# A change to a kernel

A Trainium2 kernel in raw Bass for eight cores. Each change is traced through the code before it is run; then its result is given, and at the end why.

## The inputs

From the reference program:

~~~python
D_MODEL = 1024
BATCH = 8
SEQ = 2048
DEPTH = 2
MLSTM_HEADS = 4
MLSTM_HEAD_DIM = 256
MLSTM_WIDTH = MLSTM_HEADS * MLSTM_HEAD_DIM
MLSTM_CHUNK = 128
CONV_WIDTH = 4
POOL_WINDOWS = (2, 4, 8, 16)
POOL_GROUPS = 4
POOL_GROUP_DIM = 128
POOL_WIDTH = POOL_GROUPS * POOL_GROUP_DIM
N_BRANCH = 2
SPLIT_POINTS = (
    MLSTM_WIDTH,
    2 * MLSTM_WIDTH,
    3 * MLSTM_WIDTH,
    4 * MLSTM_WIDTH,
    4 * MLSTM_WIDTH + MLSTM_HEADS,
    4 * MLSTM_WIDTH + 2 * MLSTM_HEADS,
    4 * MLSTM_WIDTH + 2 * MLSTM_HEADS + POOL_WIDTH,
)
N_IN = 4 * MLSTM_WIDTH + 2 * MLSTM_HEADS + POOL_WIDTH + N_BRANCH * D_MODEL
D_FF_DENSE = 2816
N_EXPERTS = 8
TOP_K = 2
D_FF_EXPERT = 3584
N_DENSE = (DEPTH + 1) // 2
N_MOE = DEPTH // 2
EPS = 1e-6
kernel_name = "hybrid_mlstm_pool_moe_adaln"
def setup_inputs(seed: int = 0) -> dict:
    key = jax.random.key(seed)
    ks = jax.random.split(key, 32)
    f32 = jnp.float32
    D, W, H, P = D_MODEL, MLSTM_WIDTH, MLSTM_HEADS, POOL_WIDTH
    nrm = lambda kk, shape, fan_in: jax.random.normal(kk, shape, f32) * (fan_in ** -0.5)
    noise = lambda kk, shape, s: s * jax.random.normal(kk, shape, f32)
    return {
        "x": jax.random.normal(ks[0], (BATCH, SEQ, D), f32),
        "c": jax.random.normal(ks[1], (BATCH, D), f32),
        "norm_mix": 1.0 + noise(ks[2], (DEPTH, D), 0.05),
        "norm_ffn": 1.0 + noise(ks[3], (DEPTH, D), 0.05),
        "w_ada": 0.5 * nrm(ks[4], (DEPTH, D, 6 * D), D),
        "b_ada": noise(ks[5], (DEPTH, 6 * D), 0.02),
        "w_in": nrm(ks[6], (DEPTH, D, N_IN), D),
        "conv_w": nrm(ks[7], (DEPTH, CONV_WIDTH, 2 * W), CONV_WIDTH),
        "i_bias": noise(ks[8], (DEPTH, H), 0.1),
        "f_bias": jnp.linspace(3.0, 6.0, H, dtype=f32)[None, :] + noise(ks[9], (DEPTH, H), 0.1),
        "head_gain": 1.0 + noise(ks[10], (DEPTH, W), 0.05),
        "pool_w": nrm(ks[11], (DEPTH, POOL_GROUPS, POOL_GROUP_DIM, POOL_GROUP_DIM), POOL_GROUP_DIM),
        "pool_scale": 1.0 + noise(ks[12], (DEPTH, P), 0.05),
        "proj_a": nrm(ks[13], (DEPTH, W, D), W),
        "proj_b": nrm(ks[14], (DEPTH, P, D), P),
        "w_out": nrm(ks[15], (DEPTH, D, D), D),
        "ffn_w_gate": nrm(ks[16], (N_DENSE, D, D_FF_DENSE), D),
        "ffn_w_up": nrm(ks[17], (N_DENSE, D, D_FF_DENSE), D),
        "ffn_w_down": nrm(ks[18], (N_DENSE, D_FF_DENSE, D), D_FF_DENSE),
        "router_w": nrm(ks[19], (N_MOE, D, N_EXPERTS), D),
        "router_b": noise(ks[20], (N_MOE, N_EXPERTS), 0.01),
        "moe_w_gate": nrm(ks[21], (N_MOE, N_EXPERTS, D, D_FF_EXPERT), D),
        "moe_w_up": nrm(ks[22], (N_MOE, N_EXPERTS, D, D_FF_EXPERT), D),
        "moe_w_down": nrm(ks[23], (N_MOE, N_EXPERTS, D_FF_EXPERT, D), D_FF_EXPERT),
        "final_norm": 1.0 + noise(ks[24], (D,), 0.05),
    }
~~~

## The kernel

This version passes the check below. Parts that the changes do not touch are left out, as marked.

~~~python
import numpy as np
import heapq
from contextlib import ExitStack
import concourse.bacc as bacc
import concourse.bass as bass
import bass_rust
import concourse.mybir as mybir
from concourse.bass_utils import run_bass_kernel_spmd
F32 = mybir.dt.float32
BF16 = mybir.dt.bfloat16
I32 = mybir.dt.int32
U32 = mybir.dt.uint32
# ... lines 13 to 15 left out
PE, ACT, DVE, POOL, SP = "pe", "act", "dve", "pool", "sp"
# ... lines 17 to 21 left out
DMA_LAT = 2.0
# ... lines 23 to 33 left out
class Prog:
# ... lines 35 to 66 left out
    def spans(ap):
# ... lines 68 to 80 left out
        run = esz
        outer = []
        for s, n in free:
            s *= esz
            if s <= run:
                run = s * (n - 1) + run
# ... lines 87 to 93 left out
        if total > 64:
            lo, hi = off, off + run + sum(s * (n - 1) for s, n in outer)
            outer = []
            run = hi - lo
# ... lines 98 to 105 left out
    def add(self, eng, fn, outs=(), ins=(), dur=0.2, rd=(), wr=(), chan=None, nbytes=0, tbl=None,
            seq=False, prio=None, inc=16):
# ... lines 108 to 174 left out
        before = [p.idx for p in self.ops if p.eng == eng]
# ... lines 176 to 193 left out
    def schedule(self, reorder=True, window=100000):
# ... lines 195 to 266 left out
        while done < n:
# ... lines 268 to 327 left out
                tbl = TABLES[o.tbl][0]
                d += 1.3
            busy[e] += d
            te[e] = st + d
# ... lines 332 to 338 stand in the diff
            start(o, end)
            for g in o.groups:
                if not g.left:
                    for x in ENGS:
                        if wake[x] is None:
                            wake[x] = te[x]
            self.order[e].append(o)
            self.trace.append((e, st, te[e], o.fin, i))
# ... lines 347 to 359 left out
    def prepare(self, stack):
# ... lines 361 to 380 left out
        esem = {e: stack.enter_context(nc.semaphore(self.tag + "s_" + e)) for e in ENGS if tot[e]}
        csem = {c: stack.enter_context(nc.semaphore(self.tag + "d_%d" % i)) for i, c in enumerate(chans)}
# ... lines 383 to 438 left out
    def emit(self, stack):
        block = stack.enter_context(self.nc.Block())
        def make(e):
            def run(eng):
                self.body(e, eng)
                if e == SP:
                    self.wait_all(eng, {c: v for c, v in self.chans.items()
                                        if self.seen[SP].get(("d", c), 0) < v})
# ... lines 447 to 449 left out
D, T, NP, TB, NCH = 1024, 2048, 4, 512, 4
# ... lines 451 to 454 left out
NCONST = 480
def make_consts():
    c = np.zeros((128, NCONST), np.float32)
    c[:, C_ID:C_ID + 128] = np.eye(128, dtype=np.float32)
    s = np.arange(128)[:, None]
    t = np.arange(128)[None, :]
    c[:, C_MASK:C_MASK + 128] = np.where(s > t, np.float32(1e30), np.float32(0.0))
    c[:, C_UT:C_UT + 128] = np.where(s < t, np.float32(1.0), np.float32(0.0))
    for g, win in enumerate((2, 4, 8, 16)):
        tt = np.arange(16)
        c[:, C_INVC + g * 16:C_INVC + (g + 1) * 16] = (1.0 / np.minimum(tt + 1, win)).astype(np.float32)[None, :]
    c[:, C_EI:C_EI + 8] = (np.arange(8) - 8).astype(np.float32)[None, :]
    c[:, C_EB:C_EB + 8] = (np.arange(8) * 1024).astype(np.float32)[None, :]
    c[:, C_MISC:C_MISC + 4] = -0.5
    c[:, C_MISC + 4] = 1024.0 * EPS
    c[:, C_MISC + 5] = -np.log(64.0)
# ... lines 471 to 476 stand in the diff
    out = []
    for win in (2, 4, 8, 16):
        out.append(np.where((s <= t) & (t - s < win), 1.0 / win, 0.0) - (s == t))
    for win in (2, 4, 8, 16):
        out.append(np.where(t16 + 128 - s < win, 1.0 / win, 0.0))
    first = [np.where((s <= t16) & (t16 - s < win), 1.0 / np.minimum(t16 + 1, win), 0.0) - (s == t16)
             for win in (2, 4, 8, 16)]
    hi = [np.asarray(np.asarray(f, dtype=np.float32).view(np.uint32) & 0xFFFF0000, dtype=np.uint32).view(np.float32)
          for f in first]
    out += hi
    out += [f - h for f, h in zip(first, hi)]
    return np.ascontiguousarray(np.concatenate(out, axis=1), dtype=np.float32)
def build(nc, layers=(0, 1), reorder=True):
    st = ExitStack()
    P = Prog(nc)
    def dram(name, shape, kind="ExternalInput", dt=F32):
        return nc.dram_tensor(name, list(shape), dt, kind=kind).ap()
# ... lines 494 to 514 stand in the diff
    wga_d = dram("wga", [2, 2, 128, 4096])
    wgb_d = dram("wgb", [2, 2, 128, 4096])
    wpa_d = dram("wpa", [2, 2, 128, 4096])
    wpb_d = dram("wpb", [2, 128, 4096])
# ... lines 519 to 525 stand in the diff
    con_d = nc.inline_tensor(make_consts(), name="conconst").ap()
    scrM = scratch("scrM", [2, NP, 2, 4, TB])
    scrS = scratch("scrS", [2, NP, 4])
    xs1 = scratch("xs1", [NP, 128, 4096])
    xs2 = scratch("xs2", [NP, 128, 4096])
    h2s = scratch("h2s", [NP, 128, 4096], BF16)
    XRW = scratch("xrw", [T, D])
    XS = scratch("xsort", [16384, D], BF16)
    YS = scratch("ysort", [8192, D])
    YO = scratch("yover", [8192, D])
    NW = 53200
    BIG = st.enter_context(nc.sbuf_tensor("BIG", [128, NW], F32))
    PS = st.enter_context(nc.psum_tensor("PS", [128, 4096], F32))
    P.ps = PS
    class Mem:
        def __init__(self, off, end):
            self.off, self.end = off, end
        def take(self, nbytes):
            o = self.off
            self.off = (o + nbytes + 63) // 64 * 64
            assert self.off <= self.end, ("sbuf", o, nbytes, self.end)
            return o
    def view(off, n, dt=F32):
        if dt == BF16:
            return BIG[:, off // 4:off // 4 + (n + 1) // 2].bitcast(BF16)[:, 0:n]
        v = BIG[:, off // 4:off // 4 + n]
        return v if dt == F32 else v.bitcast(dt)
    def new(mem, n, dt=F32):
        return view(mem.take(n * ESZ[dt]), n, dt)
# ... lines 555 to 564 left out
    def mm(out, pairs, first=True, last=True, dyn=None, dkey=None, w=None, after=None):
        pairs = list(pairs)
        n = w or cols(out)
        dur = len(pairs) * max(n / 2.37e3, 0.025)
        def fn(e):
            o_ = R(out) if dyn is None else R(out).shape_from_register(e.shape_register(dyn))
            ins = None
            for i, (l, r) in enumerate(pairs):
                r_ = r if dyn is None else r.shape_from_register(e.shape_register(dyn))
                ins = e.matmul(o_, lhsT=l, rhs=r_, start=(first and i == 0), stop=(last and i == len(pairs) - 1))
            return ins
        o = P.add(PE, fn, [out], [a for lr in pairs for a in lr], dur, rd=[dkey] if dkey else ())
        if after is not None:
            o.deps.setdefault(after.idx, False)
        return o
# ... lines 580 to 589 left out
    def act(out, in_, func, bias=0.0, scale=1.0, accum=None, dyn=None, dkey=None, w=None):
        n = w or cols(out)
        dur = 0.115 + n / 1.2e3 + (0.05 if not isinstance(bias, float) else 0) + (0.05 if not isinstance(scale, float) else 0)
        ins_ = [in_] + [a for a in (bias, scale) if not isinstance(a, float)]
        outs = [out] + ([accum] if accum is not None else [])
        def fn(e):
            o_, i_ = R(out), R(in_)
            if dyn is not None:
                o_ = o_.shape_from_register(e.shape_register(dyn))
                i_ = i_.shape_from_register(e.shape_register(dyn))
            kw = {} if accum is None else {"accum_out": accum}
            return e.activation(out=o_, in_=i_, func=func, bias=bias, scale=scale, **kw)
        return P.add(ACT, fn, outs, ins_, dur, tbl=TBL.get(func), rd=[dkey] if dkey else ())
# ... lines 603 to 607 left out
    def tt(eng, out, a, b, op, rate=1):
        dur = 1.35 if op == ALU.pow else ddur(eng, out, [a, b], rate)
        return P.add(eng, lambda e: e.tensor_tensor(out=R(out), in0=R(a), in1=R(b), op=op), [out], [a, b], dur)
# ... lines 611 to 617 left out
    def stt(out, a, s, b, op0, op1):
        ins_ = [a, b] + ([] if isinstance(s, (int, float)) else [s])
        return P.add(DVE, lambda e: e.scalar_tensor_tensor(out=R(out), in0=R(a), scalar=s, in1=R(b), op0=op0, op1=op1),
                     [out], ins_, ddur(DVE, out, ins_, 1))
    def cp(eng, out, in_, rate=1):
        if eng == ACT:
            return act(out, in_, AF.Identity)
        return P.add(eng, lambda e: e.tensor_copy(out=R(out), in_=R(in_)), [out], [in_], ddur(eng, out, [in_], rate))
# ... lines 626 to 633 left out
    def memset(eng, ap, val):
        return P.add(eng, lambda e: e.memset(ap, val), [ap], [], ddur(eng, ap, [ap], 1))
# ... lines 636 to 645 left out
    def dma(eng, out, in_, ch, rd=(), wr=(), cond=None, dkey=None, prio=None):
        def fn(e):
            if cond is None:
                return e.dma_start(out=out, in_=in_)
            reg, least = cond()
            def both(sem):
                with e.If_lt(reg, least):
                    e.sem_inc(sem, 16)
                with e.Else():
                    e.dma_start(out=out, in_=in_).then_inc(sem, 16)
            return both
        rd = list(rd) + ([dkey] if dkey else [])
        return P.add(eng, fn, [out], [in_], 0.55 if eng == POOL else 0.3, rd=rd, wr=wr, chan=ch,
                     nbytes=max(nbytes(out), nbytes(in_)), prio=prio)
    mem = Mem(0, NW * 4)
    CON = new(mem, NCONST)
    IDB = new(mem, 128, BF16)
    ONB = new(mem, 128, BF16)
# ... lines 664 to 682 stand in the diff
    SEL = new(mem, 32, BF16)
    CUM = new(mem, 8, BF16)
    IDXA, IDXB = new(mem, 16, I32), new(mem, 16, I32)
    IDOA, IDOB = new(mem, 16, I32), new(mem, 16, I32)
    FLG = new(mem, 1, I32)
    WA, WB = new(mem, 16), new(mem, 16)
    CNF = new(mem, 8)
    CNI = new(mem, 8, I32)
    SSQ, RSD, NHALF = new(mem, 16), new(mem, 16), CON[:, C_MISC:C_MISC + 4]
    NRING = 5
    RING = [mem.take(8192) for _ in range(NRING)]
    XPo = mem.take(32768)
    XP = view(XPo, 4096)
    H2 = view(XPo + 16384, 4096, BF16)
    HATB = view(XPo + 24576, 1024, BF16)
    XROW = view(XPo + 26624, 1024)
    M0 = mem.off
    M1 = NW * 4
    mm_ = Mem(M0, M1)
    HP = [new(mm_, 4096, BF16) for _ in range(2)]
    NG = mm_.take(10240)
    SQ = [view(NG + 8192 + i * 1024, 512, BF16) for i in range(2)]
    RR = view(NG, 512)
    NT = [view(NG + 2048 * (1 + i), 512) for i in range(2)]
    ROW = [view(NG + 2048 * i, 512) for i in range(5)]
    GCOL = [new(mm_, 64) for _ in range(2)]
# ... lines 709 to 715 stand in the diff
    QT = [new(mm_, 1024, BF16) for _ in range(2)]
    KT = [new(mm_, 1024, BF16) for _ in range(2)]
    QW = new(mm_, 1024, BF16)
    KTM = [new(mm_, 1024, BF16) for _ in range(2)]
    VTM = [new(mm_, 1024, BF16) for _ in range(2)]
# ... lines 721 to 739 stand in the diff
    HAT = new(mm_, 4096, BF16)
    MG = new(mm_, 4096, BF16)
    HBT = new(mm_, 2048, BF16)
    M2 = new(mm_, 512, BF16)
# ... lines 744 to 751 stand in the diff
        s = nring[0] % NRING
        nring[0] += 1
        v = view(RING[s], n, BF16)
        dma(POOL, v, src, ("w", s))
        return v
    def pbank(dt=F32, cands=range(8)):
        v = P.psum(cands)
        return v if dt == F32 else v.bitcast(dt)
    def run(g):
        for _ in g:
            pass
# ... lines 763 to 768 left out
                x[0] += 1
            except StopIteration:
                live.remove(x)
    def chain(*gens):
# ... lines 773 to 791 stand in the diff
            wv = k3(wload(wada_d[l, b]), 8)
            for jj in range(4):
                mm(pt[:, jj:jj + 1], [(wv[:, kc, jj * 128:(jj + 1) * 128], CACT[:, kc:kc + 1]) for kc in range(8)])
            tt(DVE, MOD[l][:, 4 * b:4 * b + 4], pt[:, 0:4], BA[:, l * 48 + 4 * b:l * 48 + 4 * b + 4], ALU.add)
            yield
    def derive1(l):
        ts(DVE, A1[l], MOD[l][:, 8:16], 1.0, ALU.add, 32.0, ALU.mult)
        tt(DVE, A1[l], A1[l], NM[:, l * 8:l * 8 + 8], ALU.mult)
        ts(DVE, HGH[l], HG[:, l * 8:l * 8 + 8], 0.5, ALU.mult)
    def derive2(l):
        ts(DVE, G1H[l], MOD[l][:, 16:24], 0.5, ALU.mult)
        ts(DVE, A2[l], MOD[l][:, 32:40], 1.0, ALU.add, 32.0, ALU.mult)
        tt(DVE, A2[l], A2[l], NF[:, l * 8:l * 8 + 8], ALU.mult)
    def norm(x3, A, sh, dst3):
        pt = pbank()
        for kc in range(8):
            act(SQ[kc % 2], x3[:, kc, :], AF.Square)
            mm(pt, [(ONB, SQ[kc % 2])], kc == 0, kc == 7)
            if kc % 2:
                yield
        act(RR, pt, AF.Ln, bias=CON[:, C_MISC + 4:C_MISC + 5])
        act(RR, RR, AF.Exp, scale=-0.5)
        for kc in range(8):
            stt(NT[kc % 2], x3[:, kc, :], A[:, kc:kc + 1], RR, ALU.mult, ALU.mult)
            act(dst3[:, kc, :], NT[kc % 2], AF.Identity, bias=sh[:, kc:kc + 1])
            if kc % 2:
                yield
# ... lines 819 to 824 stand in the diff
        mm(pif[0:36, :], [(wf[:, kc, :], hp[:, kc, :]) for kc in range(8)])
        pi, pf = pif[0:4, :], pif[32:36, :]
        rA, rB, rC, rD, rE = [r[0:4, :] for r in ROW]
        sm = SM[0:4, :]
        nbt, gmx, mloc, btot, mnext, mprev, d1, sold = [sm[:, i:i + 1] for i in range(8)]
        mcar = MCAR[0:4, :]
        if p == 0:
            memset(DVE, mcar, 0.0)
        act(rB, pf, AF.Exp, bias=NFB[32:36, l:l + 1], scale=-1.0)
        ts(DVE, rA, pi, IB[0:4, l:l + 1], ALU.add)
        act(rB, rB, AF.Ln, bias=CON[0:4, C_MISC + 6:C_MISC + 7])
        scan(rC, ones4, rB, 0.0, ALU.mult, ALU.add)
        tt(DVE, rA, rA, rC, ALU.add)
        scan(rD, zero4, rA, NEG, ALU.add, ALU.max)
        cp(DVE, nbt, rC[:, TB - 1:TB])
        cp(DVE, gmx, rD[:, TB - 1:TB])
        tt(DVE, mloc, gmx, nbt, ALU.subtract)
        ts(DVE, btot, nbt, -1.0, ALU.mult)
        tt(DVE, mnext, btot, mcar, ALU.add)
        tt(DVE, mnext, mnext, mloc, ALU.max)
        cp(DVE, mprev, mcar)
        cp(DVE, mcar, mnext)
        tt(DVE, d1, btot, mnext, ALU.subtract)
        tt(DVE, sold, d1, mprev, ALU.add)
# ... lines 849 to 854 stand in the diff
        tt(DVE, rC, rC, rD, ALU.subtract)
        act(rC, rC, AF.Exp, scale=2.0)
        act(rE, rA, AF.Exp, bias=d1)
        pg = pbank()
        pg3 = pg[:, 0:48].rearrange("p (a b) -> p a b", b=4)
        rows = [rA, rE, rC]
        tr([pg3[:, q * 4 + c, :] for q in range(3) for c in range(NCH)],
           [rows[q][:, c * 128:(c + 1) * 128] for q in range(3) for c in range(NCH)], ident[0:4, 0:4])
        cp(DVE, GCOL[p % 2][:, 0:48], pg[:, 0:48])
        dma(SP, scrS[l, p:p + 1, :].rearrange("o h -> h o"), sold, ("g", 2), wr=[("so", l, p)])
        dma(SP, SOLDB[p % 2], scrS[l, p:p + 1, :].partition_broadcast(128), ("g", 3), rd=[("so", l, p)])
    WJ = [512, 384, 256, 128]
    DOFF = [0, 512, 896, 1152]
    def proj_head(l, p, h):
# ... lines 869 to 897 stand in the diff
        tr([px[:, c * 256 + fc * 128:c * 256 + (fc + 1) * 128] for fc in range(2) for c in range(NCH)],
           [kt[:, fc, c * 128:(c + 1) * 128] for fc in range(2) for c in range(NCH)], IDB)
        act(KTM[b], px, AF.Identity)
        for c in range(NCH):
# ... lines 902 to 908 stand in the diff
        b = (p * 4 + h) % 2
        qt, kt = k3(QT[b], 2), k3(KT[b], 2)
        ktm, vtm, og = k3(KTM[b], NCH), k3(VTM[b], NCH), k3(OG[b], NCH)
        vw, hatm = k3(VW, NCH), k3(HATM, NCH)
# ... lines 913 to 916 left out
        mb = MB[h % 2]
        dma(SP, mb, scrM[l, p, 0, h:h + 1, :].partition_broadcast(128), ("mb", h % 2), rd=[("m", l, p)])
        if p > 0:
            dma(SP, WIB, scrM[l, p, 1, h:h + 1, :].partition_broadcast(128), ("wib", 0), rd=[("wi", l, p)])
            tt(POOL, k3(QW, 2), qt, WIB.unsqueeze(1).to_broadcast([128, 2, TB]), ALU.mult)
        SB = [pbank() for _ in range(3)]
# ... lines 923 to 936 left out
        for kc in range(2):
            mm(px[:, kc * 256:(kc + 1) * 256], [(ktm[:, c, kc * 128:(kc + 1) * 128], vw[:, c, :]) for c in range(NCH)])
        pn = pbank()
        for kc in range(2):
# ... lines 941 to 977 left out
        for fc in range(2):
# ... lines 979 to 982 left out
    def merge_a(l, p):
        hp, mg = k3(HP[p % 2], 8), k3(MG, 8)
# ... lines 985 to 998 left out
    def pool_branch(l, p):
        hp, hbt = k3(HP[p % 2], 8), k3(HBT, 4)
        wu = k3(wload(wu_d[l]), 8)
        bd = lambda g, c, n: BAND[:, (512, 576, 640)[c] + g * 16:(512, 576, 640)[c] + g * 16 + n]
        for c in range(NCH):
            pt = pbank()
            mm(pt, [(hp[:, kc, c * 128:(c + 1) * 128], wu[:, kc, :]) for kc in range(8)])
            cp((ACT, DVE)[c % 2], UTM[(4 * p + c) % 5], pt)
            yield
        for g in range(4):
            pt = pbank()
            gs = slice(g * 128, (g + 1) * 128)
            for c in range(NCH):
                u = UTM[(4 * p + c) % 5][:, gs]
                lo = c * 128
                if p == 0 and c == 0:
                    mm(pt[:, 0:16], [(u, bd(g, 1, 16)), (u, bd(g, 2, 16))])
                    mm(pt[:, 16:128], [(u, BAND[:, g * 128 + 16:(g + 1) * 128])])
                else:
                    mm(pt[:, lo:lo + 128], [(u, BAND[:, gs])], True, False)
                    mm(pt[:, lo:lo + 16], [(UTM[(4 * p + c - 1) % 5][:, gs], bd(g, 0, 16))], False, True)
            act(PLD[g % 2], pt, AF.Identity)
            p2 = pbank()
            mm(p2, [(PWB[l].rearrange("p (g c) -> p g c", g=4)[:, g, :], PLD[g % 2])])
            ts(DVE, hbt[:, g, :], p2, PSC[:, l * 4 + g:l * 4 + g + 1], ALU.mult)
            yield
    def merge_b(l, p):
        hp, hbt, mg = k3(HP[p % 2], 8), k3(HBT, 4), k3(MG, 8)
# ... lines 1027 to 1040 left out
    def xsrc(l, p):
        return (x_d, []) if l == 0 else (xs2, [("x2", p, k) for k in range(8)])
    def load_x(l, p):
        src, key = xsrc(l, p)
        dma(SP, XP, src[p], ("xp", 0), rd=key)
    def w_out(l, p):
        mg, xp = k3(MG, 8), k3(XP, 8)
        load_x(l, p)
        for grp in range(2):
            wv = k3(wload(wo_d[l, grp]), 8)
            for d_ in range(4):
                dc = grp * 4 + d_
                pt = pbank()
                mm(pt, [(wv[:, kc, d_ * 128:(d_ + 1) * 128], mg[:, kc, :]) for kc in range(8)])
                stt(xp[:, dc, :], pt, G1H[l][:, dc:dc + 1], xp[:, dc, :], ALU.mult, ALU.add)
                yield
        if l == 0:
# ... lines 1058 to 1078 stand in the diff
                    if p:
                        work.append((merge_a(l, p - 1), 16))
                elif h == 1:
                    if p > 1:
                        work.append((post(p - 2), 12))
                    if p:
                        work.append((merge_b(l, p - 1), 8))
# ... lines 1086 to 1110 stand in the diff
    Ao = fm.take(57344)
    AFF = [view(Ao + f * 2048, 1024, BF16) for f in range(28)]
    SPo = fm.off
    YT = [view(XPo + i * 4096, 1024) for i in range(8)]
    dmem = Mem(FBASE, M1)
    DHS0 = dmem.take(16384)
    DAFF = [new(dmem, 1024, BF16) for _ in range(22)]
# ... lines 1118 to 1124 stand in the diff
        for i in range(16):
            o_ = XS[i * 512:(i + 1) * 512, :].rearrange("(j p) d -> p j d", p=128)
            dma(SP, o_, ZT.unsqueeze(1).to_broadcast([128, 4, 1024]), ("z", i % 2), wr=[("z", i)])
    PAIRS = [(0, 1), (2, 3), (4, 5)]
    def ppair():
        return P.psum(PAIRS, "pair").rearrange("p (q t) -> p q t", q=2)
    def gate_up(blk_src, nblk, hs, aff, sgs, dyn=None):
        for i in range(nblk):
            wv = wload(blk_src(i)).rearrange("p (g k f) -> p g k f", g=2, k=8)
            for f2 in range(2):
# ... lines 1135 to 1137 left out
                for g, pt in ((0, pg), (1, pu)):
                    for q in range(2):
                        mm(pt[:, q, :], [(wv[:, g, kc, fs], hs[:, q, kc, :]) for kc in range(8)],
# ... lines 1141 to 1145 left out
    def down_dc(wv, nf, aff, dyn=None, split=True):
        pt = ppair()
        for q in range(2):
            cut = nf - 4 if (split and q == 0) else nf
            a3 = [k3(aff[f], 2) for f in range(nf)]
            mm(pt[:, q, :], [(wv[:, f, :], a3[f][:, q, :]) for f in range(cut)], True, cut == nf,
               **(dyn["pe"] if dyn else {}))
            if cut < nf:
                mm(pt[:, q, :], [(wv[:, f, :], a3[f][:, q, :]) for f in range(cut, nf)], False, True,
                   **(dyn["pe"] if dyn else {}))
        return pt
    def dense(l):
        for hf in range(2):
            hs = DHS[hf]
            for q in range(2):
                dma(SP, hs[:, q, :, :], h2s[2 * hf + q].rearrange("p (k t) -> p k t", k=8), ("dh", q),
                    rd=[("h2", 2 * hf + q)])
            for i in gate_up(lambda i: dgu_d[i], 11, hs, DAFF, DSG):
# ... lines 1164 to 1170 stand in the diff
                ps_ = slice(2 * hf, 2 * hf + 2)
                dsl = slice(dc * 512, (dc + 1) * 512)
                xv = k3(xs, 2)
                dma(SP, xv, xs1[ps_, :, dsl].rearrange("q p t -> p q t"), ("dx", dc % 3),
                    rd=[("x1", 2 * hf), ("x1", 2 * hf + 1)])
                pt = down_dc(wv, 22, DAFF, split=dc == 0)
                stt(xv, pt, MOD[l][:, 40 + dc:41 + dc], xv, ALU.mult, ALU.add)
                dma(SP, xs2[ps_, :, dsl].rearrange("q p t -> p q t"), xv, ("dy", dc % 3),
                    wr=[("x2", 2 * hf, dc), ("x2", 2 * hf + 1, dc)])
    r3 = lambda a: a.rearrange("p (t e) -> p t e", e=8)
    def route(l, p):
        hp, xp = k3(H2, 8), k3(XP, 8)
# ... lines 1183 to 1185 left out
        rw = RWB.rearrange("p (k n) -> p k n", k=8)
# ... lines 1187 to 1275 left out
        P.add(POOL, fn, [], [], 0.1, wr=[("reg", "pool")], seq=True)
# ... lines 1277 to 1312 left out
        P.add(PE, pe, [], [cn], 0.6, rd=[("reg", "pe")], wr=[("shp", q)], seq=True)
        P.add(ACT, ac, [], [cn], 0.6, rd=[("reg", "act")], wr=[("sha", q)], seq=True)
# ... lines 1315 to 1320 left out
    def load_rows(e_, k):
        q, j = k // 4, k % 4
        xr = XR[k % 4]
        r0 = e_ * 1024 + q * 512 + j * 128
        keys = [("xs", t, n) for t in range(16) for n in "ab"]
        dma(SP, xr, XS[r0:r0 + 128, :], ("xl", k % 4), rd=keys, dkey=("cond",) if j else None,
            cond=(lambda: (REG["sp"]["w%d" % e_], 128 * j + 1)) if j else None)
        px = pbank(BF16, (6, 7))
        tr([px[:, kc * 128:(kc + 1) * 128] for kc in range(8)],
           [xr[:, kc * 128:(kc + 1) * 128] for kc in range(8)], IDB)
        dst = HS[e_ % 2][:, q, :, j * 128:(j + 1) * 128]
        src = px.rearrange("p (k t) -> p k t", k=8)
        cp(DVE if k % 2 else ACT, dst, src)
    def y_rows(e_, g, k):
        q, j = k // 4, k % 4
# ... lines 1336 to 1345 stand in the diff
        ht = new(om, 1024, BF16)
        ws = [new(om, 4096, BF16) for _ in range(2)]
        sg = new(om, 128)
        af = new(om, 28 * 128, BF16)
        yt = new(om, 1024)
        K = {}
        ht3, af3, yt3 = k3(ht, 8), k3(af, 28), k3(yt, 8)
# ... lines 1353 to 1355 left out
        def wl(src, n):
            v = ws[nw[0] % 2][:, 0:n]
            row(lambda e: e.dma_start(out=v, in_=src(K[POOL][0])), [v], [], ("ow", nw[0] % 2), 0, POOL)
# ... lines 1359 to 1385 left out
    def overflow_fences(l):
# ... lines 1387 to 1396 left out
        rel = {e: st.enter_context(nc.semaphore("o_rel_" + e)) for e in ENGS if e != SP}
        def meet(e, eng, work=None):
# ... lines 1399 to 1440 left out
    def moe(l):
# ... lines 1442 to 1447 left out
        for e_ in range(NEXP):
# ... lines 1449 to 1458 left out
            for dc in range(8):
                wv = wload(mdn_d[e_, dc], 3584).rearrange("p (f d) -> p f d", f=28)
                pt = down_dc(wv, 28, AFF, dyn, split=dc == 0)
# ... lines 1462 to 1469 left out
    def gather(t, nm, dst):
        ia = (IDXA if nm == "a" else IDXB)[:, t:t + 1].bitcast(U32)
        io = (IDOA if nm == "a" else IDOB)[:, t:t + 1].bitcast(U32)
        src = YS[0:7168, :] if nm == "a" else YS
        ks = [k for k in YK if nm == "b" or k[1] < NEXP - 1]
        def fn(e):
# ... lines 1476 to 1478 left out
            with e.Else():
                og = REG["og"]
                og[1] += 16
                e.indirect_dma_start(out=dst, out_offset=None, in_=YO,
                                     in_offset=bass.IndirectOffsetOnAxis(ap=io, axis=0),
                                     bounds_check=r["bmb"], oob_is_err=False).then_inc(og[0], 16)
                e.wait_ge(og[0], og[1])
            return e.indirect_dma_start(out=dst, out_offset=None, in_=src,
# ... lines 1487 to 1495 stand in the diff
            x_, a_, b_ = [view(HSo[0] + (t % 7) * 12288 + i * 4096, 1024) for i in range(3)]
            dma(SP, x_, XRW[t * 128:(t + 1) * 128, :], ("cz", t % 4), rd=[("xr", t, 0), ("xr", t, 1)])
            gather(t, "a", a_)
            stt(x_, a_, WA[:, t:t + 1], x_, ALU.mult, ALU.add)
            gather(t, "b", b_)
            stt(x_, b_, WB[:, t:t + 1], x_, ALU.mult, ALU.add)
            ss = SSQ[:, t:t + 1]
            act(JK, x_, AF.Square, accum=ss)
            ts(DVE, ss, ss, 1.0 / 1024.0, ALU.mult, EPS, ALU.add)
# ... lines 1505 to 1516 stand in the diff
    def rest_ada():
        yield from ada(0, [10, 11])
        derive2(0)
    aside = {(0, 0): ada(0, [4, 5]), (0, 1): ada(0, [6, 7]), (0, 2): ada(0, [8, 9]), (0, 3): rest_ada()}
    for i in range(6):
        aside[(1 + i // 2, 2 + i % 2)] = ada(1, [2 * i, 2 * i + 1])
# ... lines 1523 to 1532 stand in the diff
    P.schedule(reorder)
    P.prepare(st)
    P.emit(st)
    build.prog = P
    return st
def kernel(x, c, norm_mix, norm_ffn, w_ada, b_ada, w_in, conv_w, i_bias, f_bias, head_gain,
           pool_w, pool_scale, proj_a, proj_b, w_out, ffn_w_gate, ffn_w_up, ffn_w_down,
           router_w, router_b, moe_w_gate, moe_w_up, moe_w_down, final_norm):
    f = lambda a: np.ascontiguousarray(np.asarray(a, dtype=np.float32))
    ca = np.ascontiguousarray
    x, c, w_in = f(x), f(c), f(w_in)
    nc = bacc.Bacc("TRN2", target_bir_lowering=False)
    st = build(nc)
    def col(v):
        v = f(v)
        return v.reshape(-1, 128).T
    def blocks(w, width=512):
        k, n = w.shape
        return ca(w.reshape(k // 128, 128, n // width, width).transpose(2, 1, 0, 3).reshape(n // width, 128, -1))
    def gu(g, u):
        d, n = g.shape
        gg = g.reshape(8, 128, n // 256, 256).transpose(2, 1, 0, 3)
        uu = u.reshape(8, 128, n // 256, 256).transpose(2, 1, 0, 3)
        return np.stack([gg, uu], axis=2).reshape(n // 256, 128, 4096)
    def dn(w):
        n, d = w.shape
        return w.reshape(n // 128, 128, 8, 128).transpose(2, 1, 0, 3).reshape(8, 128, -1)
    L2 = range(2)
    w_ada, proj_a, proj_b, w_out = f(w_ada), f(proj_a), f(proj_b), f(w_out)
    conv_w, pool_w = f(conv_w), f(pool_w)
    wqk = np.stack([np.stack([blocks(np.concatenate([w_in[l][:, h * 256:(h + 1) * 256],
                                                     w_in[l][:, 1024 + h * 256:1024 + (h + 1) * 256]], axis=1))[0]
                              for h in range(4)]) for l in L2])
    wvo = np.stack([np.stack([blocks(np.concatenate([w_in[l][:, 2048 + h * 256:2048 + (h + 1) * 256],
                                                     w_in[l][:, 3072 + h * 256:3072 + (h + 1) * 256]], axis=1))[0]
# ... lines 1568 to 1586 stand in the diff
        wgb=np.stack([blocks(w_in[l][:, 5640:6664]) for l in L2]),
        wpa=np.stack([blocks(proj_a[l]) for l in L2]),
        wpb=np.stack([blocks(proj_b[l], 1024)[0] for l in L2]),
# ... lines 1590 to 1604 stand in the diff
    res = run_bass_kernel_spmd(nc, in_maps, core_ids=list(range(8)))
    out = np.stack([np.ascontiguousarray(res.results[b]["out"]) for b in range(8)], axis=0)
    return out.astype(np.float32)
~~~

## The check

Each version is built for the chip and then run in the instruction-level simulator with its race detector on. The run must end, and the outputs must be finite and agree with the reference within bounds. A version can fail by a data race, a semaphore race, a deadlock, NaN or inf, wrong values, a read of memory that it has not written, or a refusal by the build. The simulator fills memory that was never written with NaN and refuses most reads of bytes that still belong to an earlier tile. The race detector takes semaphore waits and drains, with what follows from them, as order. Queue order serves between TensorE's matmuls and transposes, except in the row-tile case below; on another engine it does not order a compute instruction's write after an earlier compute instruction's read, whatever the distance. It also counts as data races, when nothing orders them, two engines on one PSUM bank and 32-partition quadrant, reads included; two matmuls from different row tiles of one tiling mode into one bank and quadrant; and two Pool instructions in which different Q7 cores both read or both write the same 16 partitions, the cores being counted from each operand's start partition. A wait on an engine's compute instruction covers its earlier compute instructions. Most reads of SBUF or PSUM bytes last written under another tensor's name are refused, padding included.

## Change 1, to the kernel above

~~~diff
--- before.py
+++ after.py
@@ -332,7 +332,7 @@
             if o.chan is not None:
                 s2 = max(te[e], dma_free[e == POOL])
                 dma_free[e == POOL] = s2 + o.nbytes / DMA_RATE
-                o.fin = dma_free[e == POOL] + DMA_LAT
+                o.fin = dma_free[e == POOL] + (DMA_LAT if e == POOL else 4.0)
             else:
                 o.fin = te[e]
             end = max(end, o.fin)
@@ -471,6 +471,7 @@
     c[:, C_MISC + 6] = 1.0
     return c
 NBAND = 4 * (128 + 16 + 16 + 16)
+NSMALL = 300
 def make_band():
     s, t = np.arange(128)[:, None], np.arange(128)[None, :]
     t16 = t[:, 0:16]
@@ -494,21 +495,11 @@
     def scratch(name, shape, dt=F32):
         return nc.dram_tensor(name, list(shape), dt).ap()
     x_d = dram("x4", [NP, 128, 4096])
-    c_d = dram("cT", [128, 8])
-    nm_d = dram("nmix", [128, 16])
-    bd_d = dram("band", [128, NBAND])
-    nf_d = dram("nffn", [128, 16])
-    ba_d = dram("bada", [128, 96])
-    cw_d = dram("cw", [128, 128])
-    ps_d = dram("psc", [128, 8])
-    hg_d = dram("hgain", [128, 16])
+    sm_d = dram("smalls", [128, NSMALL])
     fn_d = dram("fnorm", [1, D])
-    ib_d = dram("ibias", [4, 2])
-    fb_d = dram("fbias", [4, 2])
-    rb_d = dram("rb", [1, 8])
+    swa_d = dram("swa", [128, 640])
+    swb_d = dram("swb", [128, NBAND + 1024])
     wada_d = dram("wada", [2, 12, 128, 4096])
-    wif_d = dram("wif", [2, 128, 288])
-    pw_d = dram("poolw", [2, 128, 512])
     wqk_d = dram("wqk", [2, 4, 128, 4096])
     wvo_d = dram("wvo", [2, 4, 128, 4096])
     wu_d = dram("wu", [2, 128, 4096])
@@ -519,7 +510,6 @@
     wo_d = dram("wo", [2, 2, 128, 4096])
     dgu_d = dram("dgu", [11, 128, 4096])
     ddn_d = dram("ddn", [8, 128, 2816])
-    rw_d = dram("routerw", [128, 64])
     mgu_d = dram("mgu", [NEXP, 14, 128, 4096])
     mdn_d = dram("mdn", [NEXP, 8, 128, 3584])
     out_d = dram("out", [T, D], kind="ExternalOutput")
@@ -664,19 +654,19 @@
     UTB = new(mem, 128, BF16)
     ident = CON[:, C_ID:C_ID + 128]
     mask = CON[:, C_MASK:C_MASK + 128]
-    CTF, CACT = new(mem, 8), new(mem, 8, BF16)
-    NM, NF, BA, CW, PSC, HG = (new(mem, n) for n in (16, 16, 96, 128, 8, 16))
-    IB, FB = new(mem, 2), new(mem, 2)
-    RB = new(mem, 8)
+    SML = new(mem, NSMALL)
+    cuts = np.cumsum([0, 8, 16, 16, 96, 128, 8, 16, 2, 2, 8])
+    CTF, NM, NF, BA, CW, PSC, HG, IB, FB, RB = [SML[:, int(a):int(b)] for a, b in zip(cuts, cuts[1:])]
+    CACT = new(mem, 8, BF16)
     MOD = [new(mem, 48) for _ in range(2)]
     A1, G1H = [new(mem, 8) for _ in range(2)], [new(mem, 8) for _ in range(2)]
     A2 = [new(mem, 8) for _ in range(2)]
     HGH = [new(mem, 8) for _ in range(2)]
     NFB = new(mem, 2)
-    BAND = new(mem, NBAND, BF16)
-    WIF = [new(mem, 288, BF16) for _ in range(2)]
-    PWB = [new(mem, 512, BF16) for _ in range(2)]
-    RWB = new(mem, 64, BF16)
+    SWA = new(mem, 640, BF16)
+    WIF, RWB = [SWA[:, 0:288], SWA[:, 288:576]], SWA[:, 576:640]
+    SWB = new(mem, NBAND + 1024, BF16)
+    BAND, PWB = SWB[:, 0:NBAND], [SWB[:, NBAND + i * 512:NBAND + (i + 1) * 512] for i in range(2)]
     RTS = {n: new(mem, 32) for n in ("lg", "m", "o1", "o2", "l2", "row", "s1", "s2")}
     RTI = {n: new(mem, 32, I32) for n in ("pos", "par", "half")}
     RT4 = {n: new(mem, 4) for n in ("m1", "m2", "i1", "i2", "ia", "d", "w1", "w2", "c", "ra", "rs")}
@@ -709,7 +699,8 @@
     SOLDB = [new(mm_, 4) for _ in range(2)]
     SM = new(mm_, 16)
     SMALL = new(mm_, 32)
-    QTAIL = new(mm_, 64, BF16)
+    TAIL, CTAIL, CTMP = [new(mm_, 48) for _ in range(3)]
+    MB = [new(mm_, 512) for _ in range(2)]
     MCAR = new(mm_, 1)
     WHB = new(mm_, 4, BF16)
     FBASE = mm_.off
@@ -721,19 +712,17 @@
     OG = [new(mm_, 1024, BF16) for _ in range(2)]
     VW = new(mm_, 1024, BF16)
     HATM = VW
-    RAW = new(mm_, 4 * 516, BF16)
+    YC = [new(mm_, 512) for _ in range(3)]
     T5 = [new(mm_, 512) for _ in range(2)]
     SIGT = [new(mm_, 256) for _ in range(2)]
     DT = new(mm_, 1280)
     PT = new(mm_, 1280, BF16)
-    MB = [new(mm_, 512) for _ in range(2)]
     WIB = new(mm_, 512)
     TMo = mm_.take(2048)
     TMPD = view(TMo, 512)
     JUNK = view(TMo, 256, BF16)
     CST = new(mm_, 4 * 520)
     CBF = new(mm_, 4 * 520, BF16)
-    DG = [new(mm_, 512, BF16) for _ in range(2)]
     UTM = [new(mm_, 512, BF16) for _ in range(5)]
     PLD = [new(mm_, 512, BF16) for _ in range(2)]
     SG = [new(mm_, 512) for _ in range(2)]
@@ -744,8 +733,7 @@
     HROW = [view(XPo + 30720, 1024, BF16), view(NG + 8192, 1024, BF16)]
     cst4 = CST.rearrange("p (h k f) -> p h k f", h=4, k=2)
     cbf4 = CBF.rearrange("p (h k f) -> p h k f", h=4, k=2)
-    qt3 = QTAIL.rearrange("p (j t) -> p j t", j=16)
-    raw3 = RAW.rearrange("p (j t) -> p j t", j=4)
+    t4 = lambda a, h: a.rearrange("p (q j t) -> p q j t", q=2, j=8)[:, :, 2 * h:2 * h + 2, :]
     k3 = lambda a, k: a.rearrange("p (k t) -> p k t", k=k)
     nring = [0]
     def wload(src, n=4096):
@@ -773,19 +761,15 @@
         for g in gens:
             if g is not None:
                 yield from g
-    dma(SP, CON, con_d, ("c", 0))
-    dma(SP, CTF, c_d, ("c", 1))
-    for i, (a, b) in enumerate([(NM, nm_d), (BA, ba_d), (CW, cw_d), (NF, nf_d), (PSC, ps_d), (HG, hg_d),
-                                (IB[0:4, :], ib_d), (FB[32:36, :], fb_d)]):
-        dma(SP, a, b, ("c", 2 + i))
-    dma(SP, RB, rb_d.partition_broadcast(128), ("c", 10))
+    dma(SP, SML, sm_d, ("c", 0))
+    dma(ACT, XP, x_d[0], ("xp0", 0))
+    dma(SP, CON, con_d, ("c", 1))
     cp(DVE, IDB, ident)
     cp(DVE, UTB, CON[:, C_UT:C_UT + 128])
     memset(DVE, ONB, 1.0)
     memset(DVE, SMALL, 0.0)
     act(CACT, CTF, AF.Silu)
     ts(DVE, NFB[32:36, :], FB[32:36, :], -1.0, ALU.mult)
-    dma(POOL, BAND, bd_d, ("band", 0))
     def ada(l, blks):
         for b in blks:
             pt = pbank()
@@ -819,6 +803,7 @@
     ones4 = CON[0:4, C_MISC + 6:C_MISC + 7].to_broadcast([4, TB])
     zero4 = SMALL[0:4, 31:32].to_broadcast([4, TB])
     def gates(l, p):
+        yield
         hp = k3(HP[p % 2], 8)
         wf = WIF[l].rearrange("p (k n) -> p k n", k=8)
         pif = pbank()
@@ -849,6 +834,7 @@
         act(sold, sold, AF.Exp)
         ts(DVE, rD, rD, mprev, ALU.max)
         dma(SP, scrM[l, p, 0], rD, ("g", 0), wr=[("m", l, p)])
+        yield
         ts(DVE, rB, rD, mprev, ALU.subtract)
         act(rB, rB, AF.Exp, bias=CON[0:4, C_MISC + 5:C_MISC + 6], scale=-1.0)
         dma(SP, scrM[l, p, 1], rB, ("g", 1), wr=[("wi", l, p)])
@@ -869,29 +855,34 @@
         b = (p * 4 + h) % 2
         hp = k3(HP[p % 2], 8)
         wq = k3(wload(wqk_d[l, h]), 8)
-        if p == 0:
-            memset(POOL, raw3[:, :, 0:3], 0.0)
-        else:
-            cp(POOL, raw3[:, :, 0:3], qt3[:, h * 4:h * 4 + 4, 0:3])
-        for j4 in range(4):
-            pt = pbank()
-            mm(pt, [(wq[:, kc, j4 * 128:(j4 + 1) * 128], hp[:, kc, :]) for kc in range(8)])
-            act(raw3[:, j4, 3:3 + TB], pt, AF.Identity)
-            yield
         for j4 in range(4):
             qk, fc = j4 // 2, j4 % 2
             j = qk * 8 + h * 2 + fc
-            dg = DG[j4 % 2].rearrange("p (t c) -> p t c", t=4)
-            tt(POOL, dg, ident.unsqueeze(1).to_broadcast([128, 4, 128]),
-               CW[:, l * 64 + j * 4:l * 64 + j * 4 + 4].unsqueeze(2).to_broadcast([128, 4, 128]), ALU.mult)
-            py = pbank()
-            mm(py, [(dg[:, t_, :], raw3[:, j4, t_:t_ + TB]) for t_ in range(4)])
+            tap = lambda i: CW[:, l * 64 + j * 4 + i:l * 64 + j * 4 + i + 1]
+            pt = pbank()
+            mm(pt, [(wq[:, kc, j4 * 128:(j4 + 1) * 128], hp[:, kc, :]) for kc in range(8)])
+            y = YC[j4 % 3]
+            act(y, pt, AF.Identity, scale=tap(3))
+            if p:
+                tt(DVE, y[:, 0:3], y[:, 0:3], CTAIL[:, j * 3:j * 3 + 3], ALU.add)
+            for i in range(3):
+                stt(y[:, 3 - i:TB], pt[:, 0:TB - 3 + i], tap(i), y[:, 3 - i:TB], ALU.mult, ALU.add)
+            if p + 1 < NP:
+                cp(DVE, TAIL[:, j * 3:j * 3 + 3], pt[:, TB - 3:TB])
             t5 = T5[j4 % 2]
-            act(t5, py, AF.Tanh, scale=0.5)
-            stt(k3((QT, KT)[qk][b], 2)[:, fc, :], t5, 1.0, py, ALU.add, ALU.mult)
-            if j4 % 2:
-                yield
-        cp(POOL, qt3[:, h * 4:h * 4 + 4, 0:3], raw3[:, :, TB:TB + 3])
+            act(t5, y, AF.Tanh, scale=0.5)
+            stt(k3((QT, KT)[qk][b], 2)[:, fc, :], t5, 1.0, y, ALU.add, ALU.mult)
+            yield
+        if p + 1 < NP:
+            tl, ct, cm_ = t4(TAIL, h), t4(CTAIL, h), t4(CTMP, h)
+            cw4 = CW[:, l * 64:l * 64 + 64].rearrange("p (q j t) -> p q j t", q=2, j=8)[:, :, 2 * h:2 * h + 2, :]
+            for q in range(2):
+                tq, cq, mq, wq_ = [v[:, q] for v in (tl, ct, cm_, cw4)]
+                tt(POOL, cq, tq, wq_[:, :, 0:1].to_broadcast([128, 2, 3]), ALU.mult)
+                tt(POOL, mq[:, :, 0:2], tq[:, :, 1:3], wq_[:, :, 1:2].to_broadcast([128, 2, 2]), ALU.mult)
+                tt(POOL, mq[:, :, 2:3], tq[:, :, 2:3], wq_[:, :, 2:3], ALU.mult)
+                tt(POOL, cq[:, :, 0:2], cq[:, :, 0:2], mq[:, :, 0:2], ALU.add)
+                tt(POOL, cq[:, :, 0:1], cq[:, :, 0:1], mq[:, :, 2:3], ALU.add)
         wv = k3(wload(wvo_d[l, h]), 8)
         kt = k3(KT[b], 2)
         px = pbank(BF16)
@@ -902,7 +893,7 @@
             pt = pbank()
             mm(pt, [(hp[:, kc, c * 128:(c + 1) * 128], wv[:, kc, :]) for kc in range(8)])
             act(SIGT[c % 2], pt[:, 256:512], AF.Tanh, scale=0.5)
-            cp(DVE, VTM[b][:, c * 256:(c + 1) * 256], pt[:, 0:256])
+            cp(ACT, VTM[b][:, c * 256:(c + 1) * 256], pt[:, 0:256])
             ts(DVE, OG[b][:, c * 256:(c + 1) * 256], SIGT[c % 2], 1.0, ALU.add)
             yield
     def chunk_head(l, p, h):
@@ -1058,21 +1049,20 @@
             dma(SP, xs1[p], XP, ("xst", 0), wr=[("x1", p)])
     def norm2(l, p):
         return norm(k3(XP, 8), A2[l], MOD[l][:, 24:32], k3(H2, 8))
-    def mixer_loads(l):
-        dma(POOL, WIF[l], wif_d[l], ("wif", l))
-        dma(POOL, PWB[l], pw_d[l], ("pwb", l))
     def norm1(l, p):
         return norm(k3(XP, 8), A1[l], MOD[l][:, 0:8], k3(HP[p % 2], 8))
     def mixer(l, post, aside):
         run(proj_head(l, 0, 0))
+        if l == 0:
+            dma(POOL, SWB, swb_d, ("swb", 0))
         for p in range(NP):
             for h in range(4):
                 chunk_head(l, p, h)
                 work = []
                 if h < 3:
-                    work.append((proj_head(l, p, h + 1), 10))
+                    work.append((proj_head(l, p, h + 1), 9))
                 elif p + 1 < NP:
-                    work.append((proj_head(l, p + 1, 0), 10))
+                    work.append((proj_head(l, p + 1, 0), 9))
                 if h == 0:
                     if p > 1:
                         work.append((norm2(l, p - 2), 8))
@@ -1086,25 +1076,25 @@
                 elif h == 2:
                     if p + 1 < NP:
                         load_x(l, p + 1)
-                    work.append((chain(norm1(l, p + 1) if p + 1 < NP else None, pool_branch(l, p)), 16))
+                    if p + 1 < NP:
+                        work.append((chain(norm1(l, p + 1), gates(l, p + 1)), 18))
+                    work.append((pool_branch(l, p), 8))
                 elif p:
                     work.append((w_out(l, p - 1), 8))
                 a = aside.get((p, h))
                 if a is not None:
                     work.append((a, 2))
                 weave(*work)
-                if h == 2 and p + 1 < NP:
-                    gates(l, p + 1)
         weave((norm2(l, NP - 2), 8), (merge_a(l, NP - 1), 16))
         weave((post(NP - 2), 12), (merge_b(l, NP - 1), 8))
         run(w_out(l, NP - 1))
         run(norm2(l, NP - 1))
         run(post(NP - 1))
     fm = Mem(M0, M1)
-    ROWS = [new(fm, 512) for _ in range(4)]
     SGF = [new(fm, 1024) for _ in range(2)]
     XRo = fm.take(8192)
     XR = [view(XRo + i * 2048, 1024, BF16) for i in range(4)]
+    ROWS = [new(fm, 512) for _ in range(8)]
     fm.off = max(fm.off, FBASE)
     HSo = [fm.take(16384) for _ in range(2)]
     HS = [view(o, 8192, BF16).rearrange("p (q k t) -> p q k t", q=2, k=8) for o in HSo]
@@ -1118,7 +1108,7 @@
     DSG = [new(dmem, 1024) for _ in range(2)]
     DHS1 = dmem.take(16384)
     DHS = [view(o, 8192, BF16).rearrange("p (q k t) -> p q k t", q=2, k=8) for o in (DHS0, DHS1)]
-    DXS = [new(dmem, 1024) for _ in range(3)]
+    DXS = [new(dmem, 1024) for _ in range(2)] + [XROW]
     ZT = view(XPo + 24576, 1024, BF16)
     def clear_sorted():
         memset(POOL, ZT, 0.0)
@@ -1164,7 +1154,7 @@
                 if hf and i == 2:
                     load_x(1, 0)
                     run(norm1(1, 0))
-                    gates(1, 0)
+                    run(gates(1, 0))
             for dc in range(8):
                 wv = wload(ddn_d[dc], 2816).rearrange("p (f d) -> p f d", f=22)
                 xs = DXS[dc % 3]
@@ -1336,10 +1326,10 @@
         px = pbank(F32, (6, 7))
         yv = [YT[g * 4 + d_][:, q * 512 + j * 128:q * 512 + (j + 1) * 128] for d_ in range(4)]
         tr([px[:, d_ * 128:(d_ + 1) * 128] for d_ in range(4)], yv, ident)
-        rw = ROWS[k % 4]
+        rw = ROWS[k]
         cp(DVE if k % 2 else ACT, rw, px)
         r0 = e_ * 1024 + q * 512 + j * 128
-        dma(SP, YS[r0:r0 + 128, g * 512:(g + 1) * 512], rw, ("ys", k % 4), wr=[("y", e_, g, k)])
+        dma(SP, YS[r0:r0 + 128, g * 512:(g + 1) * 512], rw, ("ys", k), wr=[("y", e_, g, k)])
     def overflow(l):
         om = Mem(FBASE, M1)
         xr, yr = new(om, 1024, BF16), new(om, 1024)
@@ -1487,9 +1477,7 @@
                                         in_offset=bass.IndirectOffsetOnAxis(ap=ia, axis=0),
                                         bounds_check=r["bm" + nm], oob_is_err=False)
         P.add(POOL, fn, [dst], [ia, io], 1.1, rd=ks + [("reg", "pool")], chan=("ga" + nm, t % 4), nbytes=524288)
-    cm = Mem(SPo, M1)
-    FNR = new(cm, 1024)
-    JK = new(cm, 1024, BF16)
+    FNR, JK = view(XRo, 1024), view(XRo + 4096, 1024, BF16)
     def combine():
         dma(SP, FNR, fn_d.partition_broadcast(128), ("fn", 0))
         for t in range(16):
@@ -1505,12 +1493,12 @@
             tt(POOL, RSD[:, t:t + 1], ss, NHALF[:, 0:1], ALU.pow)
             stt(x_, x_, RSD[:, t:t + 1], FNR, ALU.mult, ALU.mult)
             dma(SP, out_d[t * 128:(t + 1) * 128, :], x_, ("o", t % 4), wr=[("o", t)])
-    load_x(0, 0)
-    run(ada(0, [0, 1, 2, 3]))
+    run(ada(0, [0, 1]))
+    dma(POOL, SWA, swa_d, ("swa", 0))
+    run(ada(0, [2, 3]))
     derive1(0)
-    mixer_loads(0)
     run(norm1(0, 0))
-    gates(0, 0)
+    run(gates(0, 0))
     def post0(p):
         dma(SP, h2s[p], H2, ("h2st", 0), wr=[("h2", p)])
         yield
@@ -1523,10 +1511,8 @@
     mixer(0, post0, aside)
     derive1(1)
     derive2(1)
-    mixer_loads(1)
     clear_sorted()
     dense(0)
-    dma(POOL, RWB, rw_d, ("rw", 0))
     pool_reg()
     mixer(1, lambda p: route(1, p), {})
     moe(1)
@@ -1568,19 +1554,12 @@
                               for h in range(4)]) for l in L2])
     mg_, mu_, md_ = f(moe_w_gate)[0], f(moe_w_up)[0], f(moe_w_down)[0]
     shared = dict(
-        nmix=ca(np.concatenate([col(norm_mix[l]) for l in L2], axis=1)),
-        nffn=ca(np.concatenate([col(norm_ffn[l]) for l in L2], axis=1)),
-        bada=ca(np.concatenate([col(b_ada[l]) for l in L2], axis=1)),
-        cw=ca(np.concatenate([conv_w[l].reshape(4, 16, 128).transpose(2, 1, 0).reshape(128, 64) for l in L2], axis=1)),
-        psc=ca(np.concatenate([col(pool_scale[l]) for l in L2], axis=1)),
-        hgain=ca(np.concatenate([col(head_gain[l]) for l in L2], axis=1)),
         fnorm=ca(f(final_norm).reshape(1, D)),
-        ibias=ca(f(i_bias).T), fbias=ca(f(f_bias).T), rb=ca(f(router_b)[0].reshape(1, 8)),
         wada=np.stack([blocks(w_ada[l]) for l in L2]),
-        band=make_band(),
-        wif=np.stack([blocks(np.concatenate([w_in[l][:, 4096:4100], np.zeros((D, 28), np.float32),
-                                             w_in[l][:, 4100:4104]], axis=1), 36)[0] for l in L2]),
-        poolw=ca(np.stack([pool_w[l].transpose(1, 0, 2).reshape(128, 512) for l in L2])),
+        swa=ca(np.concatenate([blocks(np.concatenate([w_in[l][:, 4096:4100], np.zeros((D, 28), np.float32),
+                                             w_in[l][:, 4100:4104]], axis=1), 36)[0] for l in L2]
+                              + [blocks(f(router_w)[0], 8)[0]], axis=1)),
+        swb=ca(np.concatenate([make_band()] + [pool_w[l].transpose(1, 0, 2).reshape(128, 512) for l in L2], axis=1)),
         wqk=wqk, wvo=wvo,
         wu=np.stack([blocks(w_in[l][:, 4104:4616])[0] for l in L2]),
         wga=np.stack([blocks(w_in[l][:, 4616:5640]) for l in L2]),
@@ -1590,15 +1569,21 @@
         wo=np.stack([blocks(w_out[l]) for l in L2]),
         dgu=ca(gu(f(ffn_w_gate)[0], f(ffn_w_up)[0])),
         ddn=ca(dn(f(ffn_w_down)[0])),
-        routerw=blocks(f(router_w)[0], 8)[0],
         mgu=np.stack([gu(mg_[e], mu_[e]) for e in range(NEXP)]),
         mdn=np.stack([dn(md_[e]) for e in range(NEXP)]),
     )
+    bias4 = np.zeros((128, 4), np.float32)
+    bias4[0:4, 0:2] = f(i_bias).T
+    bias4[32:36, 2:4] = f(f_bias).T
+    smalls = [col(norm_mix[l]) for l in L2] + [col(norm_ffn[l]) for l in L2] + [col(b_ada[l]) for l in L2]
+    smalls += [conv_w[l].reshape(4, 16, 128).transpose(2, 1, 0).reshape(128, 64) for l in L2]
+    smalls += [col(pool_scale[l]) for l in L2] + [col(head_gain[l]) for l in L2]
+    smalls += [bias4, np.broadcast_to(f(router_b)[0].reshape(1, 8), (128, 8))]
     in_maps = []
     for b in range(8):
         m = dict(shared)
         m["x4"] = ca(x[b].T.reshape(8, 128, NP, TB).transpose(2, 1, 0, 3).reshape(NP, 128, 4096))
-        m["cT"] = ca(col(c[b]))
+        m["smalls"] = ca(np.concatenate([col(c[b])] + smalls, axis=1))
         in_maps.append(m)
     with st:
         pass
~~~

### Trace

1. Hunks in order.
 - `schedule`: modelled DMA latency 4.0 off POOL. `NSMALL = 300`.
 - DRAM inputs: thirteen small tensors become `smalls`, `swa`, `swb`.
 - Persistent SBUF: `SML`, `SWA`, `SWB`, sliced under the old names.
 - Mixer SBUF: `QTAIL`, `RAW`, `DG` go; `TAIL/CTAIL/CTMP`, `YC` come; `MB` moves below `FBASE`.
 - Startup DMAs: `XP` loaded from ACT.
 - `gates`: becomes a generator.
 - `proj_head`: conv moves from PE to ACT and DVE, reading PSUM; Pool builds the carry. `VTM` copy goes to ACT.
 - `mixer`: SWB load added, weave altered.
 - Feed-forward: eight `ROWS`, new order; `DXS[2]` = `XROW`; `FNR`/`JK` on `XRo`.
 - Host packing follows.

2. Packing. `cuts` from widths 8,16,16,96,128,8,16,2,2,8 gives 0,8,24,40,136,264,272,288,290,292,300: ten slices for ten names. Host order is c, norm_mix, norm_ffn, b_ada, conv, psc, hgain, `bias4`, router_b, the same order and widths (b_ada 2×48, conv 2×64, `bias4` 4). `bias4[0:4, 0:2]` feeds `IB[0:4]`; `bias4[32:36, 2:4]` lands at columns 290:292, which is `FB[32:36]`. SWA is 288+288+64 = 640. SWB is 704+512+512, and `NBAND` = 4·176 = 704. The packing agrees.

3. First reads of the packed weights. `WIF[0]` is read in `gates(0, 0)`, after `dma(POOL, SWA, ...)` in program order. `BAND` and `PWB` are first read in `pool_branch(0,0)` at h=2; `dma(POOL, SWB, ...)` is traced before the p loop. `RWB` and `WIF[1]` are in persistent memory and stay. Both loads cast F32 to BF16, which the Trainium skill's DMA page ties to the GpSimd queue; they are on POOL. `dma(ACT, XP, x_d[0], ...)` has no cast and ACT is an HWDGE issuer; `norm1(0,0)` reads XP afterwards. Every slice has a writer.

4. Conv arithmetic. `act(y, pt, Identity, scale=tap(3))` gives w3·x[t]. For i=0, `y[:, 3:512]` adds `pt[:, 0:509]`·w0; i=1: `y[:, 2:512]` adds `pt[:, 0:510]`·w1; i=2: `y[:, 1:512]` adds `pt[:, 0:511]`·w2. That is a causal four-tap filter. The tail holds x[-3],x[-2],x[-1]. Pool: cq = w0·(x-3,x-2,x-1); mq[0:2] = w1·(x-2,x-1); mq[2] = w2·x-1; adds give cq[0] = w0x-3+w1x-2+w2x-1, cq[1] = w0x-2+w1x-1, cq[2] = w0x-1. These are the terms missing from y[0:3]. At p=0 no carry is added, so layer 1 does not see layer 0's tail; at p=3 none is produced.

5. Carry indexing. `t4` splits 48 columns as q=2, j=8, t=3; slice 2h..2h+1 matches `j = qk*8 + h*2 + fc`, columns j·3. `cw4` splits 64 as 2·8·4 with matching j. Shapes: `cq` [128,2,3], the tap broadcast [128,2,3], `mq[:, :, 0:2]` [128,2,2]. All Pool operands are SBUF and start at partition 0, so core k stays on its own partitions. The four TAIL groups of a head are all written by DVE before the Pool block, since the loop over j4 ends first.

6. New DVE operands. Each `stt` has one PSUM tensor (`pt`) and one SBUF tensor (`y`), within the one-PSUM-input limit; output is fp32 SBUF in place at identical addresses. The scalar is [128,1]. Legal.

7. Bank question: can ACT and DVE read `pt` together? The additions to `y` need ACT's `y`, so they follow it. `cp(DVE, TAIL..., pt[:, TB - 3:TB])` has no data tie to ACT, so a reordering scheduler could place it early. Whether `add` orders cross-engine readers of one bank is in lines left out. The printed old code gives evidence: `act(SIGT..., pt[:, 256:512])` and `cp(DVE, VTM..., pt[:, 0:256])` read one bank with no other tie, and that version passes a check that counts reads against reads. So the tracker evidently orders bank users. The new `cp(ACT, VTM...)` removes that pair altogether. No failure is shown here, though the closure leans on hidden code.

8. `gates` as generator. Every caller is converted: two `run(gates(...))` and the `chain`. After the second `yield` it reads rB's row, rD, rA, `mprev`, `d1` in `ROW` and `SM`. Interleaved at h=2 are `proj_head(l,p,3)`, `pool_branch` and perhaps `ada`; the printed writes of these touch none of NG, SM or MCAR. `pif` is fully consumed before that yield. `norm1(l,p+1)` precedes it in the chain, so HP[(p+1)%2] is complete; the former user of that slot, `merge_b(l,p-1)`, is traced at h=1. `pool_branch(l,p)` uses HP[p%2].

9. Mixer space in bytes. Persistent: constants and small tiles 12608, ring 40960, XPo 32768, so M0 = 86336; M1 = 212800; available 126464. To FBASE: HP 16384, NG 10240, GCOL 512, SOLDB 128, SM 64, SMALL 128, tails 576, MB 4096, MCAR 64, WHB 64 = 32256. QT, KT, QW, KTM, VTM 18432 → 50688; OG, VW 6144 → 56832; YC 6144 → 62976; T5, SIGT 6144 → 69120; DT, PT 7680 → 76800; WIB, TMo 4096 → 80896; CST, CBF 12480 → 93376; UTM, PLD, SG 11264 → 104640; HAT, MG, HBT, M2 21504 → 126144. It fits with 320 bytes left.

10. Dense space: 32256 + DHS0 16384 + DAFF 45056 + DSG 8192 + DHS1 16384 + two DXS 8192 = 126464. The assert is `self.off <= self.end`, so equality is accepted. A third DXS would not fit, which explains `XROW`: XPo+26624..30720, clear of XP (0..16384), H2 (to 24576) and ZT (to 26624). Its shape, 1024 F32, fits `k3(xs, 2)`. It is otherwise named for layer-1 routing, later in the trace.

11. MoE layout. SGF 0..8192, XR 8192..16384, ROWS 16384..32768 relative to M0. `fm.off` = max(32768, 32256) = 32768, so HS starts after ROWS. `rw = ROWS[k]` with k 0..7 is in range. FNR and JK take 6144 of XR's 8192 bytes; combine's rows begin at HSo[0], disjoint from them.

12. Correction to step 11's ease: `FBASE` itself is still 32256, and `overflow` allocates from FBASE, so `xr` overlaps the last 512 bytes of ROWS[7]. Can the overflow path overwrite ROWS[7] while its YS DMA reads it? The fence lines are left out. That path is for an expert with more than its 1024 main rows; with 4096 assignments over eight experts the mean is 512 and the router is random, so it is unlikely to run. This remains open here.

13. Remaining: the latency number alters the order. Channels shrink overall: nine `c`, `band`, `wif`, `pwb`, `rw` go; four `ys`, `xp0`, `swa`, `swb` come, so semaphores do not overflow.

14. Weighing: no certain fault is found. The riskiest new access is the `TAIL` copy from PSUM beside ACT's read, closed by inference from the old `SIGT`/`VTM` pair; the ROWS[7] overlap comes second. The tightest build point, `DXS`, closes on the `<=` in `take`. A pass is forecast.

Verdict before the run: it passes the check (chance of passing: 85 in 100).

### Result

The version passed the check. It also gave the right result on a Trainium2 chip.

## Why change 1 passed

A near version read memory that it had not written, or went out of bounds:

~~~text
RuntimeError: Attempt to read data for sbuf tensor BIG (id: 6) accessed memory that's partially uninitialized
~~~

From that version to this one:

~~~diff
--- before.py
+++ after.py
@@ -763,5 +763,5 @@
                 yield from g
     dma(SP, SML, sm_d, ("c", 0))
-    dma(ACT, XP, x_d[0], ("xp", 0))
+    dma(ACT, XP, x_d[0], ("xp0", 0))
     dma(SP, CON, con_d, ("c", 1))
     cp(DVE, IDB, ident)
@@ -1092,8 +1092,8 @@
         run(post(NP - 1))
     fm = Mem(M0, M1)
-    ROWS = [new(fm, 512) for _ in range(8)]
     SGF = [new(fm, 1024) for _ in range(2)]
     XRo = fm.take(8192)
     XR = [view(XRo + i * 2048, 1024, BF16) for i in range(4)]
+    ROWS = [new(fm, 512) for _ in range(8)]
     fm.off = max(fm.off, FBASE)
     HSo = [fm.take(16384) for _ in range(2)]
~~~

The tight place is a partial write: in `gate_up`, `act(sg, pg, AF.Silu, ...)` with `dyn` writes only the columns that the shape register gives, yet the `tt` on DVE after it reads all of `sg`, an `SGF` buffer. In `load_rows` every `j` above 0 has a `cond`: if the expert's `w` register is below `128 * j + 1`, the DMA is replaced by a bare `sem_inc`, yet `tr` still reads all of `xr`. Those bytes have an older writer: `moe` clears all of `XR` with a `memset` before the loads.

The memset of `view(XRo, 4096, BF16)` in `moe` supplies one, whatever the order of `fm`. With `SGF` first, `SGF` lies at 0 to 8192 from M0, which is `HP[0]`, and `XR` at 8192 to 16384, which is `HP[1]`, both filled on all partitions by `norm1`.

The near version took `ROWS` first, putting `XR` at 24576 to 32768, over the last 2048 bytes of `NG`, then `GCOL`, `SOLDB`, `SM`, `SMALL`, the tails, `MB`, `MCAR`, `WHB` and 512 bytes past `FBASE`. `GCOL` is written only in columns 0:48, the printed writes of `SM` and `MCAR` touch rows 0:4, and the paddings of `SOLDB`, `MCAR` and `WHB` belong to nobody. "partially uninitialized" in `BIG` fits not that but `SGF[1]`, whose second half the near version put over `ROW[3]`, written only on rows 0:4.

The message names no pair; likely it is `SGF[1]` (20480 to 24576), over `NT[1]` and `ROW[3]`, read by the `tt` of `gate_up`. Most reads of never-written bytes are refused in the check. The channel edit from `xp` to `xp0` leaves the bytes of `XP` alone, so it does not explain the message.

The trace in hindsight. The forecast was right, but no step tested the risk that the near version hit. Step 11 has the right offsets for `SGF` and never asks what the partial write in `gate_up` leaves to be read.

False: step 1, "thirteen small tensors": fourteen declarations go. Step 6, "Each `stt` has one PSUM tensor": the last, on `t5` and `y`, has two SBUF tensors.

Step 7 rests on left-out bank tracking and step 12 on left-out fences; the simulator pass settles the first for this schedule. The 512 bytes that `ROWS[7]` shares with `overflow` are still in the passing version; whether that path ran is not shown. The space sums of steps 9 and 10 recount correctly.

To carry over. When a change moves a buffer whose load can be skipped, or whose write can be partial, at run time but which is read whole regardless, list what earlier wrote every byte of its new range, on all partitions and in the padding.
